# A change to a kernel

A Trainium2 kernel in raw Bass. Each change is traced through the code before it is run; then its result is given, and at the end why.

## The inputs

From the reference program:

~~~python
D_MODEL = 1024
BATCH = 1
SEQ = 2048
DEPTH = 2
DEC_BATCH = 1
DEC_SEQ = 32
PAST_LEN = 256
CHUNK = 64
N_EVEN = (DEPTH + 1) // 2
N_ODD = DEPTH // 2
EPS = 1e-6
HEAD_DIM = 64
N_HEADS = 8
N_KV_HEADS = 2
Q_PER_KV = N_HEADS // N_KV_HEADS
ATTN_WIDTH = N_HEADS * HEAD_DIM
KV_WIDTH = N_KV_HEADS * HEAD_DIM
WINDOW = 128
WIN_CHUNKS = WINDOW // CHUNK
ROPE_THETA = 10000.0
NEG_INF = -1e30
SSM_WIDTH = 512
SSM_GROUP = 16
SSM_GROUPS = SSM_WIDTH // SSM_GROUP
SSM_STATE = 64
DT_MIN = 1e-3
DT_MAX = 1e-1
CONV_WIDTH = D_MODEL
CONV_K = 3
EVEN_IN = 2 * ATTN_WIDTH + 2 * KV_WIDTH + 2 * SSM_WIDTH
EVEN_SPLITS = [ATTN_WIDTH, ATTN_WIDTH + KV_WIDTH, ATTN_WIDTH + 2 * KV_WIDTH, 2 * ATTN_WIDTH + 2 * KV_WIDTH, 2 * ATTN_WIDTH + 2 * KV_WIDTH + SSM_WIDTH]
MIX_WIDTH_EVEN = ATTN_WIDTH + SSM_WIDTH
ODD_IN = 4 * CONV_WIDTH
kernel_name = 'chunk_causal_swa_s5_shortconv_step'
~~~

The reference program's inputs, by name, type and shape:

~~~text
x_prompt: float32 [1, 2048, 1024]
x_sample: float32 [1, 32, 1024]
c_prompt: float32 [1, 1024]
c_sample: float32 [1, 1024]
cache_attn_k: float32 [1, 1, 128, 2, 64]
cache_attn_v: float32 [1, 1, 128, 2, 64]
state_ssm_re: float32 [1, 1, 32, 64]
state_ssm_im: float32 [1, 1, 32, 64]
state_conv: float32 [1, 1, 2, 1024]
norm_g: float32 [2, 1024]
w_ada: float32 [2, 1024, 3072]
b_ada: float32 [2, 3072]
w_in_even: float32 [1, 1024, 2304]
attn_sinks: float32 [1, 8]
ssm_a_re: float32 [1, 32, 64]
ssm_a_im: float32 [1, 32, 64]
ssm_log_step: float32 [1, 32]
ssm_b_re: float32 [1, 32, 64, 16]
ssm_b_im: float32 [1, 32, 64, 16]
ssm_c_re: float32 [1, 32, 16, 64]
ssm_c_im: float32 [1, 32, 16, 64]
ssm_d: float32 [1, 512]
w_glu: float32 [1, 512, 1024]
b_glu: float32 [1, 1024]
w_out_even: float32 [1, 1024, 1024]
w_in_odd: float32 [1, 1024, 4096]
conv_w: float32 [1, 3, 1024]
w_out_odd: float32 [1, 1024, 1024]
final_g: float32 [1024]
~~~

## The kernel

This version passes the check below. Parts that the changes do not touch are left out, as marked.

~~~python
from contextlib import ExitStack
import numpy as np
import concourse.bass as bass
from concourse import mybir
F32 = mybir.dt.float32
F32R = mybir.dt.float32r
BF16 = mybir.dt.bfloat16
ALU = mybir.AluOpType
ACT = mybir.ActivationFunctionType
AX = mybir.AxisListType
P = 128
D = 1024
KT = D // P
SEQ = 2048
DEC = 32
PAST = 256
NBLK = 4
TB = SEQ // NBLK
# ... lines 19 to 27 left out
NQ = GROUPS // 2
# ... lines 29 to 34 left out
CHUNKS = ([f"u{i}" for i in range(4)] + ["k", "v", "xr0", "xi0", "xr1", "xi1"]
          + [f"q{i}" for i in range(4)] + [f"ga{i}" for i in range(4)]
# ... lines 37 to 42 left out
PAIRS = ([f"u{i}" for i in range(4)] + ["k", "v", "q0", "q1", ("xr0", "xi0"), ("xr1", "xi1"), "q2", "q3"]
         + [f"ga{i}" for i in range(4)]
# ... lines 45 to 47 left out
PAIR_OF = {c: i for i, p in enumerate(PAIRS) for c in (p if isinstance(p, tuple) else (p,))}
WIDE = [c for c in SPLIT if c != "v" and c not in ("u0", "u1", "u2", "u3")]
WCOLS = (DEC + TB) // 2
# ... lines 51 to 63 left out
class Stream:
    def __init__(self, nc, ctx, name, n, tp, psum, full, index):
# ... lines 66 to 69 left out
        self.prompt = name == "p"
        self.psum, self.full = psum, full
        NT = self.NT
        self.count = {
            "x_loaded": 16, "rope_loaded": 16, "y_stored": 16,
            "squared0": 8, "squared1": 8, "squared2": 8, "summed0": 6, "summed1": 6, "summed2": 6,
            "mean0": 1, "mean1": 1, "mean2": 1, "rstd0": 1, "rstd1": 1, "rstd2": 1,
            "diag0": 1, "diag1": 1, "diag2": 1, "scaled0": 8, "scaled1": 8, "y_ready": 8,
            "h_hi0": 8, "h_hi1": 8, "h0": 8, "h1": 8, "g_hi0": 8, "g_hi1": 8, "g0": 8, "g1": 8, "u_used": 3,
            "u_copied": NT, "u_moved": 16 * NT, "u_grouped": 1, "u_turned": 4, "kv_kept": 2, "v_ready": 1,
            "cos_part": 5, "swapped": 5, "sin_part": 5, "roped": 5,
# ... lines 81 to 88 left out
        shared = [("squared", ["squared0", "squared1", "squared2"]), ("summed", ["summed0", "summed1", "summed2"]),
                  ("mean", ["mean0", "mean1", "mean2"]), ("rstd", ["rstd0", "rstd1", "rstd2"]),
                  ("diag", ["diag0", "diag1", "diag2"]), ("scaled", ["scaled0", "scaled1", "y_ready"]),
# ... lines 92 to 105 left out
        self.rises, self.sem = {}, {}
        for sem_name, events in shared + [(k, [k]) for k in self.count if k not in {e for _, es in shared for e in es}]:
            handle = ctx.enter_context(nc.semaphore(f"{name}_{sem_name}"))
            total = sum(self.count[e] for e in events)
            for i, e in enumerate(events):
# ... lines 111 to 114 left out
    def order(self):
# ... lines 116 to 119 left out
        rows = lambda l: (f"nb{l}", [("y_ready" if l == 2 else f"scaled{l}", 8)])
        rotated = lambda i: (f"q{i}", [("cos_part", i + 2), ("swapped", i + 2)])
        first = 0 if self.prompt else 1
        names = [(first, *sums(0)), (first, *rows(0))]
        for blk in range(1, (NBLK if self.prompt else 1) + 1):
            last = not self.prompt or blk == NBLK
# ... lines 126 to 129 left out
            now = [("k", [("cos_part", 1), ("swapped", 1)]), ("v", [("v_ready", 1)]), rotated(0), rotated(1)]
# ... lines 131 to 133 left out
            now += [(f"ga{i}", [("gate", i + 1)]) for i in range(4)]
# ... lines 135 to 156 left out
    def wide(self, blk, name):
        return name in WIDE and (not self.prompt or blk == NBLK)
    def take(self, pe, blk, name):
        b, _, held = self.uses[blk, name]
        for S, b0, freed in held:
# ... lines 162 to 186 left out
    def wait(self, eng, blk, what, k):
        total, before = self.rises[what]
        eng.wait_ge(self.sem[what], blk * total + before + k)
def last_order():
    each = lambda who, names: [(who, n) for n in names]
    now = each("p", [f"u{t}" for t in range(4)]) + [("s", "u0"), ("p", "nc2-"), ("p", "nb2-")]
    now += [("w", "k"), ("p", "v"), ("s", "v"), ("w", "q0"), ("w", "q1")]
    now += [(S, f"ut{a}") for S in "ps" for a in range(4)]
    now += [(S, f"x{r}{h}") for h in range(2) for r in "ri" for S in "ps"]
    now += each("w", ["q2", "q3"] + [f"ga{i}" for i in range(4)])
# ... lines 197 to 210 left out
def plan(prompt, sample):
    held, filled = [[] for _ in range(8)], [0] * 8
    by = {"p": prompt, "s": sample}
    for S in (prompt, sample):
        S.uses, S.freed = {}, {}
    def use(S, blk, name, b, holders):
        filled[b] += 1
        S.uses[blk, name] = b, filled[b], holders
    for S in (prompt, sample):
        for n, (blk, name, freed) in enumerate(S.order()):
            S.freed[blk, name] = freed
            if (S.prompt and blk < NBLK and (NBLK - 1, "nc2") != (blk, name) != (NBLK - 1, "nb2")) \
# ... lines 223 to 227 left out
    for who, name in last_order():
        if who == "w":
# ... lines 230 to 232 left out
            use(sample, 1, name, b, [])
            use(prompt, NBLK, name, b + 1, holders)
            held[b] = [(S, blk, S.freed[blk, name]) for S, blk in ((prompt, NBLK), (sample, 1))]
            held[b + 1] = held[b][:1]
            at += 2
        else:
            S, b = by[who], at % 8
            blk = 1 if who == "s" else NBLK - 1 if name.endswith("-") else NBLK
# ... lines 241 to 243 left out
def encoder(nc, vec, bc, d_skip, consts, mask, rope, xs, w_ada, w_dense, caches, outs):
    y_out, k_out, v_out, hre_out, him_out, conv_out = outs
    ctx = ExitStack()
    with ctx:
        def sb(name, shape, dt=F32):
            return ctx.enter_context(nc.sbuf_tensor(name, shape, dt))
        def sem(name):
            return ctx.enter_context(nc.semaphore(name))
        banks = ctx.enter_context(nc.psum_tensor("banks", [P, 8 * 512], F32))
        psum = [banks[:, 512 * i:512 * (i + 1)] for i in range(8)]
        full = [sem(f"bank{i}_full") for i in range(8)]
        prompt = Stream(nc, ctx, "p", TB, P, banks, full, 0)
        sample = Stream(nc, ctx, "s", DEC, DEC, banks, full, 1)
        plan(prompt, sample)
# ... lines 258 to 273 left out
        cos_t = sb("cos_t", [P, NQ, TB // L])
        sin_t = sb("sin_t", [P, NQ, TB // L])
# ... lines 276 to 280 left out
        hh_wide = sb("hh", [P, KT, DEC + TB], F32R)
        hl_wide = sb("hl", [P, KT, DEC + TB], F32R)
        for S in (prompt, sample):
# ... lines 284 to 286 left out
            at = slice(DEC, DEC + TB) if S.prompt else slice(0, DEC)
# ... lines 288 to 306 left out
        S = prompt
        S.ut = sb("p_ut", [P, 4, 512])
        S.q = S.ut[:, :, :]
        work = sb("work", [P, NQ * 9 * CH])
        half = S.ut[:, :, :].rearrange("p a b -> p (a b)")
        S.wk = [work[:, 0:TB * 2], work[:, TB * 2:TB * 4], half[:, 0:TB * 2], half[:, TB * 2:TB * 4]]
        pp_mem = sb("pp_mem", [P, NH * S.KW + NQ * 9 * CH])
        p_mem, pT_mem = pp_mem[:, 0:NH * S.KW], pp_mem[:, NH * S.KW:NH * S.KW + 2 * NH * P]
        S.p = p_mem.rearrange("p (h w) -> p h w", h=NH)
        S.pT = pT_mem.rearrange("p (k h n) -> p k h n", k=2, h=NH)
        S.im = [p_mem[:, 0:NQ * S.NC], p_mem[:, NQ * S.NC:2 * NQ * S.NC]]
        for S in (prompt, sample):
            S.uj = pp_mem[S.u0:S.u0 + S.NC, 0:L * 512].rearrange("p (j m) -> p j m", j=L)
        S = prompt
        S.yc = p_mem[:, 0:2 * TB].rearrange("p (a n) -> p a n", a=2)
        S.pb = pT_mem[:, 0:2 * (TB + 2)].rearrange("p (a n) -> p a n", a=2)
        S.sq = pT_mem[:, 0:2 * TB].rearrange("p (a n) -> p a n", a=2)
        S.sum = pT_mem[:, 2 * TB:3 * TB]
        S.diag = pT_mem[:, 3 * TB:4 * TB].rearrange("p (t n) -> p t n", t=S.NT)
        S.x_early = u_rows[:, :, :]
        S.norm = [(S.x_early, work[:, 0:2 * TB].rearrange("p (a n) -> p a n", a=2), work[:, 2 * TB:3 * TB],
                   work[:, 3 * TB:4 * TB].rearrange("p (t n) -> p t n", t=S.NT))] + [(S.x, S.sq, S.sum, S.diag)] * 2
        S = sample
        at = NH * S.KW
        S.q = sb("s_q", [P, 4, S.N])
        S.ut = work[:, 0:512].rearrange("p (a b) -> p a b", a=4)
        s_wk = sb("s_wk", [P, 4 * NQ * S.NC])
        S.wk = [s_wk[:, i * NQ * S.NC:(i + 1) * NQ * S.NC] for i in range(4)]
        S.p = work[0:S.TP, 0:at].rearrange("p (h w) -> p h w", h=NH)
        S.pT = work[:, at:at + 2 * NH * S.TP].rearrange("p (k h n) -> p k h n", k=2, h=NH)
        S.im = [sb(f"s_im{i}", [P, NQ * S.NC])[:, :] for i in range(2)]
        S.yc = s_wk[:, 0:2 * S.N].rearrange("p (a n) -> p a n", a=2)
        S.pb = s_wk[:, 2 * S.N:4 * S.N + 4].rearrange("p (a n) -> p a n", a=2)
        S.sq = S.im[0].rearrange("p (a n) -> p a n", a=2)
        S.sum = S.im[1][:, 0:S.N]
        S.diag = S.im[1][:, S.N:2 * S.N].rearrange("p (t n) -> p t n", t=1)
        S.norm = [(S.x, S.sq, S.sum, S.diag)] * 3
# ... lines 344 to 418 left out
        def split_lo(pool, blk, name):
# ... lines 420 to 423 left out
            hi, lo = parts(blk, name)
            pool.tensor_tensor(lo, raw(n), hi.bitcast(F32), ALU.subtract).then_inc(split, 1)
# ... lines 426 to 430 left out
        def streams_of(b):
            return [(prompt, b)] + ([(sample, 1)] if b == NBLK else [])
# ... lines 433 to 449 left out
        def _(sp):
# ... lines 451 to 453 left out
            for dst, src in ((ident[:, :], consts[0]), (bc_in, bc),
                             (d_in, d_skip), (mask_in, mask),
                             (sample.x[:, :, :], xs[1]), (sample.rope[:, :, :], rope[1]),
                             (sample.kT[:, 0:WINDOW], caches[0]), (sample.v[:, 0, :], caches[1]),
                             (sample.tail[:, :, :],
# ... lines 459 to 491 left out
                    i = int(name[3])
                    src = glu_scratch[i:i + 2].rearrange("a p m -> p a m")
                elif name.startswith("xr"):
                    at = SLOT * int(name[2])
                    src = scratch[0].rearrange("p (a m) -> p a m", a=2)[:, :, at:at + SLOT]
                else:
                    at = SLOT * int(name[5])
                    src = scratch[1:3, :, at:at + SLOT].rearrange("a p m -> p a m")
                sp.dma_start(pair[:, s, :, :].bitcast(F32), src).then_inc(pair_in[s], 16)
            def load_x(blk):
                sp.dma_start(prompt.x[:, :, :], xs[0][:, :, blk * TB - TB:blk * TB])\
                    .then_inc(prompt.sem["x_loaded"], 16)
            def load_rope(blk):
                sp.dma_start(prompt.rope[:, :, :], rope[0][:, :, blk * TB - TB:blk * TB])\
                    .then_inc(prompt.sem["rope_loaded"], 16)
            def store_y(S, b):
                S.wait(sp, b, "y_ready", 8)
                dst = y_out[0][:, :, b * TB - TB:b * TB] if S.prompt else y_out[1]
                sp.dma_start(dst, S.g[:, :, :]).then_inc(S.sem["y_stored"], 16)
            def next_rope(blk, held):
                if held == "out0_0" and blk < NBLK:
                    prompt.wait(sp, blk, "roped", 5)
                    load_rope(blk + 1)
            for n in (NEARLY, NEARLY + 1):
                load_raw(n)
            sp.wait_ge(filled, 7)
            for j in range(L):
                sp.dma_start(intra_stage[CH * j:CH * j + CH, :, CH * j:P], kt_rows[:, :, 0:P - CH * j])\
                    .then_inc(kt_moved, 16)
            for i, held in enumerate(PAIRS + [None] * 3):
                if held == "q2":
                    sp.wait_ge(kt_moved, 16 * L)
                    sp.dma_start(scratch[1], intra_stage).then_inc(scratch_out, 16)
                elif held == "ga2":
                    for j in range(4):
                        sp.dma_start(glu_scratch[j], w_dense[DENSE.index(f"glu{j}")]).then_inc(kt_moved, 16)
                elif held == ("intra0", "cout0"):
                    sp.wait_ge(scratch_out, 48)
                    load_x(1)
                if isinstance(held, tuple):
                    load_pair(1, held)
                elif held and SPLIT.index(held) >= NEARLY + NRAW:
                    load_raw(SPLIT.index(held))
                if held == "u1":
                    sp.wait_ge(ada_turned, NROW)
                    load_rope(1)
                next_rope(1, held)
                if i >= 3 and not isinstance(PAIRS[i - 3], tuple):
                    store_parts(SPLIT.index(PAIRS[i - 3]))
            for blk in range(2, NBLK + 1):
                for held in PAIRS:
                    load_pair(blk, held)
                    if held == "q1":
                        store_y(prompt, blk - 1)
# ... lines 546 to 553 stand in the diff
                S.wait(sp, b, "v_ready", 1)
                sp.dma_start(v_out[i], S.v[0:S.TP, S.NT, :]).then_inc(outputs, 16)
                S.wait(sp, b, "tail_kept", 8)
                sp.dma_start(conv_out[i], S.tail[:, :, :]).then_inc(outputs, 16)
            for S, b in ((prompt, NBLK), (sample, 1)):
                S.wait(sp, b, "h_re", 3)
# ... lines 560 to 567 stand in the diff
            c_in = v("c").rearrange("p (k s) -> p k s", k=KT)
            def ada_chunk(i):
                j = i // 4
                pe.wait_ge(raw_in[i % NADASLOT], 16 * (i // NADASLOT + 1))
                for k in range(2):
                    mm = pe.matmul(psum[2 + j % 2][0:2, :], c_in[:, 2 * (i % 4) + k, :],
                                   ada_slots[i % NADASLOT][:, 512 * k:512 * k + 512],
                                   start=(i % 4 == 0 and k == 0), stop=(i % 4 == 3 and k == 1))
                mm.then_inc(ada_used, 1)
            def ada_turn(j):
                pe.wait_ge(ada_rows, j + 1)
                for m in range(4):
                    at = 2 * (4 * j + m)
                    mm = pe.transpose(psum[5][:, at:at + 2], ada_row[:, j % 2, m * P:(m + 1) * P], ident[0:2, 0:2])
                mm.then_inc(ada_turned, 1)
            def b_powers(n):
                if n == 0:
                    pe.wait_ge(dve_built, B_POWERS)
                if n >= 2:
                    pe.wait_ge(prep_free, n - 1)
                src = powers if n < 4 else powers_im
                for a in range(4):
                    q = 4 * (n % 4) + a
                    mm2 = pe.transpose(psum[n % 2][:, a * P:(a + 1) * P],
                                       src[:, q, :, :].rearrange("p j c -> p (j c)"), ident[:, :])
                mm2.then_inc(prep_full, 1)
            def toeplitz_rows(m):
                if m == 0:
                    pe.wait_ge(dve_built, C_POWERS)
                pe.wait_ge(prep_free, 8 + 2 * m)
                for a in range(4):
                    q = 4 * m + a
                    for c, (w, x) in enumerate(((powers, cpow), (powers_im, cpow_im))):
                        for gg in range(2):
                            rows = slice(HD * gg, HD * gg + HD)
                            mm = pe.matmul(psum[gg][0:CH, a * P:(a + 1) * P], w[rows, q, L - 1, :],
                                           x[rows, q, 0:L, :].rearrange("p j c -> p (j c)"), start=(c == 0),
                                           stop=(c == 1))
                            if a == 3 and c == 1:
                                mm.then_inc(prep_full, 1)
            pe.wait_ge(vec_loaded, 16)
            for i in range(NADA - 4):
                ada_chunk(i)
                if i == 3:
                    pe.wait_ge(const_loaded, NCONST)
                if i % 4 == 3 and i > 4:
                    ada_turn(i // 4 - 1)
                if B_STEPS <= i < B_STEPS + 4:
                    b_powers(2 * (i - B_STEPS))
                    b_powers(2 * (i - B_STEPS) + 1)
                elif C_STEPS <= i < C_STEPS + 4:
                    toeplitz_rows(i - C_STEPS)
            def three(o, stationary, moving, first, last):
                (ah, al), (bh, bl) = stationary, moving
# ... lines 622 to 627 left out
            def project(blk, names, streams, ready=None, freed=None):
                S, w, o = prompt, [], []
                for k in range(KT):
# ... lines 631 to 633 left out
                    for n, name in enumerate(names):
# ... lines 635 to 637 left out
                        hi, lo = [x[:, k, :] for x in w[n]]
                        if blk < NBLK:
                            mm = three(o[n][:, 0:S.N], (hi, lo), (S.hh[:, k, :], S.hl[:, k, :]), k == 0, k == KT - 1)
# ... lines 641 to 643 left out
                        for step, (x, h) in enumerate(((hi, hh_wide), (hi, hl_wide), (lo, hh_wide))):
                            for half in range(2):
# ... lines 646 to 648 left out
                                if k == KT - 1 and step == 2:
                                    mm.then_inc((prompt if half else sample).fills(NBLK if half else 1, name), 1)
# ... lines 651 to 656 left out
            def norm_sums(S, blk, l):
# ... lines 658 to 660 left out
                for part, x in enumerate((total, sq[:, (KT - 1) % 2, :])):
# ... lines 662 to 726 left out
            def run_block(blk, streams, last=False):
# ... lines 728 to 782 left out
                for name in ["q2", "q3"] + [f"ga{i}" for i in range(4)]:
# ... lines 784 to 828 left out
                for i in range(4):
                    w = weights(chunk(pe, blk, f"glu{i}"), 4)
                    for S, b in streams(blk):
                        for part, name in enumerate((f"gl{i}", f"a{i}")):
# ... lines 833 to 862 left out
            norm_sums(sample, 1, 0)
# ... lines 864 to 868 left out
            norm_rows(sample, 1, 0)
            for blk in range(1, NBLK + 1):
                run_block(blk, streams_of, last=blk == NBLK)
        @block.scalar
        def _(act):
# ... lines 874 to 912 left out
            act.dma_start(prompt.g[:, :, :], xs[0][:, :, 0:TB]).then_inc(prompt.sem["x_early"], 16)
# ... lines 914 to 949 left out
            def swap(S, b, use, n):
                o = S.read(act, b, use)
                if n >= 2:
                    S.wait(act, b, "roped", n - 1)
                for a in range(4):
                    to, fr = 32 * a, 32 * (a ^ 1)
                    ins = act.activation(S.sw[to:to + 32, n % 2, :], o[fr:fr + 32, 0:S.N], ACT.Copy)
                ins.then_inc(S.sem["swapped"], 1)
            def exps(S, b, t):
                for j in range(4):
                    o = S.read(act, b, f"s{t}_{j}")
                    S.wait(act, b, "neg_max", 4 * t + j + 1)
                    if t > 0 and j == 0:
                        S.wait_full(act, b, f"pt{t - 1}_3")
                    for a in range(2):
                        h = 2 * j + a
                        ins = act.activation(S.p[0:S.TP, h, :], o[0:S.TP, 256 * a:256 * a + S.KW], ACT.Exp,
                                             bias=S.st[0:S.TP, 1, h:h + 1], scale=HD ** -0.5,
                                             accum_out=S.st[0:S.TP, 2, h:h + 1])
                    ins.then_inc(S.sem["exped"], 1)
                    if j % 2:
                        S.wait(act, b, "sink_in", t + 1)
                        at = slice(2 * j - 2, 2 * j + 2)
                        act.activation(S.st[0:S.TP, 4, at], S.st[0:S.TP, 3, at], ACT.Exp)\
                            .then_inc(S.sem["sink_exp"], 1)
            def turned(S, b, t):
                for a in range(2):
                    o = S.read(act, b, f"pt{t}_{2 * a}")
                    if t > 0:
                        S.wait_full(act, b, f"o{t - 1}")
                    act.activation(S.pT[:, 0, 4 * a:4 * a + 4, :],
                                   o[:, 0:4 * S.TP].rearrange("p (i n) -> p i n", i=4), ACT.Copy)\
                        .then_inc(S.sem["pt_act"], 1)
            def gate_tanh(S, b, use, n):
                o = S.read(act, b, use)
                if n >= 2:
                    S.wait(act, b, "gate", n - 1)
                elif n == 0:
                    S.wait(act, b, "roped", 5)
                act.activation(S.t1[:, n % 2, :], o[:, 0:S.N], ACT.Tanh, scale=0.5).then_inc(S.sem["tanh_gate"], 1)
            def run_block(blk, streams, last=False):
                hi = lambda name: split_hi(act, blk, name, streams)
                hi("v")
                for S, b in streams(blk):
                    chunks = S.TP // L
                    for t in range(S.NT):
                        o = S.read(act, b, f"u{t}")
                        act.activation(ut(S, t), o[0:S.TP, :], ACT.Copy).then_inc(S.sem["u_copied"], 1)
                    if S.prompt and blk > 1:
                        prompt.wait_full(act, blk - 1, "nb2")
                    for t in range(S.NT):
                        S.wait(act, b, "u_copied", t + 1)
                        act.dma_start(S.uj[t * chunks:(t + 1) * chunks, :, :], ut(S, t))\
                            .then_inc(S.sem["u_moved"], 16)
                for S, b in streams(blk):
                    swap(S, b, "k", 0)
                hi("q0")
                hi("q1")
                for S, b in streams(blk):
                    swap(S, b, "q0", 1)
                hi("q2")
                hi("q3")
                for S, b in streams(blk):
                    swap(S, b, "q1", 2)
                for name, i in (("ga0", None), ("ga1", 2), ("ga2", 3), ("ga3", None)):
                    hi(name)
                    for S, b in streams(blk):
                        if i:
                            swap(S, b, f"q{i}", 1 + i)
                for i in range(4):
                    for S, b in streams(blk):
                        gate_tanh(S, b, f"ga{i}", i)
                for c in range(4):
                    for S, b in streams(blk):
                        for a in (2 * c, 2 * c + 1):
                            o = S.read(act, b, f"y{a}")
                            act.activation(
                                S.u[:, :, 4 * a * CH:4 * (a + 1) * CH].rearrange("n i (g c) -> n g i c", g=4),
                                o[0:S.NC, :].rearrange("n (g i c) -> n g i c", g=4, i=L),
                                ACT.Gelu_apprx_tanh).then_inc(S.sem["gelu"], 1)
                    if c == 2:
                        hi("gs0")
                        hi("gs1")
                for t in range(4):
                    for S, b in streams(blk):
                        if S.prompt and t == 0:
                            exps(S, b, 0)
                    if t < 2:
                        hi(f"gs{t + 2}")
                    for S, b in streams(blk):
                        gate_tanh(S, b, f"gs{t}", 4 + t)
                    for S, b in streams(blk):
                        if S.prompt:
                            turned(S, b, t)
                            if t + 1 < S.NT:
                                exps(S, b, t + 1)
                        elif t == 0:
                            exps(S, b, 0)
                        elif t == 1:
                            turned(S, b, 0)
                for S, b in streams(blk):
                    for k in range(4):
                        round_mixed(S, b, 0, k)
                for i in range(4):
                    for S, b in streams(blk):
                        o = S.read(act, b, f"gl{i}")
                        if i >= 1:
                            S.wait(act, b, "mixed_s", i)
                        else:
                            S.wait(act, b, "gate", 8)
                        act.activation(S.t1[:, 0, :], o[:, 0:S.N], ACT.Tanh, scale=0.5, bias=bglu_half[:, i:i + 1])\
                            .then_inc(S.sem["glu_parts"], 1)
                        o = S.read(act, b, f"a{i}")
                        act.activation(S.t1[:, 1, :], o[:, 0:S.N], ACT.Identity, scale=0.25,
                                       bias=bglu_quarter[:, i:i + 1]).then_inc(S.sem["glu_parts"], 1)
                        if i >= 1:
                            round_mixed(S, b, 0, 3 + i)
                    if i < 2:
                        hi(f"out0_{i}")
                for S, b in streams(blk):
                    round_mixed(S, b, 0, 7)
                for i in range(8):
                    if i < 7:
                        hi(f"out0_{i + 2}" if i < 6 else "c0")
                    for S, b in streams(blk):
                        square(S, b, 1, [i])
                hi("hv0")
# ... lines 1077 to 1079 left out
                if not last:
                    prompt.wait_full(act, blk, "yt3")
                    act.dma_start(prompt.x_early, xs[0][:, :, blk * TB:blk * TB + TB])\
                        .then_inc(prompt.sem["x_early"], 16)
                for i in range(KT):
                    if not last and i > 0:
                        square(prompt, blk, 0, (0, 1) if i == 1 else (i,))
                    hi(f"g{i}")
# ... lines 1088 to 1092 left out
                    hi(f"b{i}")
                    hi(f"c{i + 1}" if i < 7 else "out1_0")
# ... lines 1095 to 1100 left out
                    hi(f"hv{i + 1}" if i < 7 else "out1_1")
# ... lines 1102 to 1104 left out
                for i in range(8):
                    if i < 6:
                        hi(f"out1_{i + 2}")
                    if i == 6 and not last:
                        shift(prompt, blk, 0)
                    for S, b in streams(blk):
                        square(S, b, 2, [i])
            square(sample, 1, 0)
            square(prompt, 0, 0, range(4))
            copy_rows((9,))
            square(prompt, 0, 0, range(4, KT))
            for name in ("u0", "u1", "u2", "u3"):
                split_hi(act, 1, name, streams_of)
            copy_rows((10, 11))
            act.wait_ge(prep_done, 2)
            shift(prompt, 0, 0)
            split_hi(act, 1, "k", streams_of)
            shift(sample, 1, 0)
            for blk in range(1, NBLK + 1):
                run_block(blk, streams_of, last=blk == NBLK)
        @block.gpsimd
        def _(pool):
            for dst, value in ((ones[:, :], 1.0), (half_exp[:, :], -0.5), (intra_stage, 0.0),
                               (prompt.kT[:, TB:TB + WINDOW], 0.0), (prompt.v[:, prompt.NT, :], 0.0),
                               (prompt.last[:, :, :], 0.0), (prompt.tail[:, :, :], 0.0)):
                pool.memset(dst, value).then_inc(filled, 1)
            pool.wait_ge(filled, 7)
            for S in (prompt, sample):
                for what, n in S.count.items():
                    if what not in S.unprimed:
                        pool.sem_inc(S.sem[what], n)
            pool.sem_inc(prep_done, 1)
            def add_squares(S, b, l, k):
                if k in (0, KT - 1):
                    return
                sq, total = S.norm[l][1:3]
                S.wait(pool, b, f"squared{l}", k + 1)
                if k > 1:
                    S.wait(pool, b, f"summed{l}", k - 1)
                before = sq[:, 0, :] if k == 1 else total
                pool.tensor_tensor(total, before, sq[:, k % 2, :], ALU.add).then_inc(S.sem[f"summed{l}"], 1)
            def inverse_root(S, b, l):
                S.wait(pool, b, f"mean{l}", 1)
                pool.tensor_tensor(S.rcol[0:S.TP, 1, 0:S.NT], S.rcol[0:S.TP, 0, 0:S.NT], half_exp[0:S.TP, 0:S.NT],
                                   ALU.pow).then_inc(S.sem[f"rstd{l}"], 1)
            def rotate(S, b, n, dst):
                S.wait(pool, b, "swapped", n + 1)
                if S.prompt:
                    S.wait(pool, b, "rope_loaded", 16)
                sw = S.sw[:, n % 2, :]
                pool.tensor_tensor(sw, sw, S.rope[:, 1, :], ALU.mult).then_inc(S.sem["sin_part"], 1)
                S.wait(pool, b, "sin_part", n + 1)
                S.wait(pool, b, "cos_part", n + 1)
                pool.tensor_tensor(dst, S.t1[:, n % 2, :], sw, ALU.add).then_inc(S.sem["roped"], 1)
            def run_block(blk, streams, last=False):
                lo = lambda name: split_lo(pool, blk, name)
                lo("v")
                for S, b in streams(blk):
                    if S.prompt:
                        S.wait(pool, b, "kv_kept", 2)
                    rotate(S, b, 0, S.kT[:, WINDOW:WINDOW + S.N])
                for name in ("q0", "q1", "q2", "q3", "ga0"):
                    lo(name)
                for half in range(2):
                    for S, b in streams(blk):
                        n = NQ * S.NC // 2
                        S.wait(pool, b, "x_turned", half + 1)
                        at = slice(half * n, half * n + n)
                        pool.tensor_tensor(S.wk[0][:, at], S.wk[0][:, at], S.wk[1][:, at], ALU.add)\
                            .then_inc(S.sem["x_tilde"], 1)
                        pool.tensor_tensor(S.wk[2][:, at], S.wk[2][:, at], S.wk[3][:, at], ALU.subtract)\
                            .then_inc(S.sem["x_tilde"], 1)
                lo("ga1")
                for S, b in streams(blk):
                    S.wait(pool, b, "scanned", 2)
                    view = lambda x: x.rearrange("p (q n) -> p q n", q=NQ)
                    pool.tensor_tensor(view(S.im[0]), view(S.wk[3]), cos_t[:, :, 0:S.NC], ALU.mult)
                    pool.tensor_tensor(view(S.im[1]), view(S.wk[1]), sin_t[:, :, 0:S.NC], ALU.mult)\
                        .then_inc(S.sem["im_parts"], 1)
                    S.wait(pool, b, "im_parts", 1)
                    for gg in range(2):
                        rows = slice(HD * gg, HD * gg + HD)
                        pool.tensor_tensor(S.H[HD:P, gg::2, 1:S.NC + 1], view(S.im[0])[rows], view(S.im[1])[rows],
                                           ALU.add).then_inc(S.sem["h_im"], 1)
                        S.wait(pool, b, "h_im", gg + 1)
                    pool.tensor_tensor(S.last[:, 1, :], view(S.im[0])[:, :, S.NC - 1], view(S.im[1])[:, :, S.NC - 1],
                                       ALU.add).then_inc(S.sem["h_im"], 1)
                for i, name in enumerate((None, "ga2", "ga3", None)):
                    for S, b in streams(blk):
                        if i == 0:
                            S.wait(pool, b, "h_re", 3)
                        rotate(S, b, 1 + i, S.q[:, i, :])
                    if name:
                        lo(name)
                for name in ("gs0", "gs1", "gs2", "gs3"):
                    lo(name)
                for i in range(8):
                    lo(f"out0_{i}")
                    if i >= 2:
                        for S, b in streams(blk):
                            add_squares(S, b, 1, i - 2)
                lo("c0")
                for k in (6, 7):
                    for S, b in streams(blk):
                        add_squares(S, b, 1, k)
                for S, b in streams(blk):
                    inverse_root(S, b, 1)
                lo("hv0")
                for i in range(KT):
                    if not last and i > 0:
                        for k in (0, 1) if i == 1 else (i,):
                            add_squares(prompt, blk, 0, k)
                    for name in (f"g{i}", f"b{i}") + ((f"c{i + 1}", f"hv{i + 1}") if i < 7 else ("out1_0", "out1_1")):
                        lo(name)
                    for S, b in streams(blk):
                        S.wait(pool, b, "gate_b", i + 1)
                        S.wait(pool, b, "conv_step", 3 * i + 3)
                        pool.tensor_tensor(S.g[:, i, :], S.t1[:, i % 2, :], S.yc[:, i % 2, :], ALU.mult)\
                            .then_inc(S.sem["mixed_c"], 1)
                if not last:
                    inverse_root(prompt, blk, 0)
                for i in range(8):
                    if i < 6:
                        lo(f"out1_{i + 2}")
                    for S, b in streams(blk):
                        add_squares(S, b, 2, i)
                for S, b in streams(blk):
                    inverse_root(S, b, 2)
            for k in range(KT):
                add_squares(sample, 1, 0, k)
            for name in ("u0", "u1", "u2", "u3"):
                split_lo(pool, 1, name)
            for S, b in ((prompt, 0), (sample, 1)):
                inverse_root(S, b, 0)
            pool.wait_ge(ada_used, NADA)
            pool.memset(prompt.H[:, :, prompt.NC], 0.0).then_inc(filled, 1)
            pool.wait_ge(prep_done, 2)
            split_lo(pool, 1, "k")
            for blk in range(1, NBLK + 1):
                run_block(blk, streams_of, last=blk == NBLK)
        @block.vector
        def _(dve):
            step = [0]
            def fire(ins):
                step[0] += 1
                ins.then_inc(prep_dve, 1)
            def settle():
                dve.wait_ge(prep_dve, step[0])
            def do(ins):
                fire(ins)
# ... lines 1255 to 1327 left out
            for r, src in enumerate((cpow, cpow_im)):
# ... lines 1329 to 1335 left out
            while n < TB // L:
# ... lines 1337 to 1342 left out
            for S in (prompt, sample):
                do(dve.tensor_copy(S.coef[:, :, :], decay[:, :].unsqueeze(2).to_broadcast([P, NQ, S.NC])))
            settle()
            for S in (prompt, sample):
# ... lines 1347 to 1378 left out
            def output(S, b, k):
                o = S.read(dve, b, "nb2")
                dve.scalar_tensor_tensor(out=S.g[:, k, :], in0=S.x[:, k, :], scalar=v("final_g")[:, k:k + 1],
                                         in1=o[:, 0:S.N], op0=ALU.mult, op1=ALU.mult).then_inc(S.sem["y_ready"], 1)
# ... lines 1383 to 1398 left out
            def shared_read(S, b, what, k):
                if S.prompt and b < NBLK:
                    S.wait(dve, b, what, k)
                else:
                    prompt.wait(dve, NBLK, what, k)
                    sample.wait(dve, 1, what, k)
            def cos_part(S, b, use, n):
                o = S.read(dve, b, use)
                if S.prompt:
                    S.wait(dve, b, "rope_loaded", 16)
                if n >= 2:
                    S.wait(dve, b, "roped", n - 1)
                shared_read(S, b, "swapped", n + 1)
                dve.tensor_tensor(S.t1[:, n % 2, :], o[:, 0:S.N], S.rope[:, 0, :], ALU.mult)\
                    .then_inc(S.sem["cos_part"], 1)
            def turn_inputs(S, b, half):
# ... lines 1415 to 1421 left out
                for i, (x, t) in enumerate(((xr, cos_t), (xi, sin_t), (xi, cos_t), (xr, sin_t))):
# ... lines 1423 to 1450 left out
            def gate(S, b, use, n):
                if S.prompt and n == 0:
                    S.wait(dve, b - 1, "y_stored", 16)
# ... lines 1454 to 1465 left out
                    dve.scalar_tensor_tensor(out=S.st[0:S.TP, 1, at], in0=S.st[0:S.TP, 0, at], scalar=-HD ** -0.5,
                                             in1=nsink[0:S.TP, at], op0=ALU.mult, op1=ALU.min)\
                        .then_inc(S.sem["neg_max"], 1)
                if S.prompt and t == 0:
                    dve.tensor_copy(mask_k[:, 0, :], mask_k[:, 1, :]).then_inc(S.sem["mask_set"], 1)
                S.wait(dve, b, "neg_max", 4 * t + 4)
                dve.tensor_tensor(S.st[0:S.TP, 3, :], S.st[0:S.TP, 1, :], v("sinks")[0:S.TP, :], ALU.add)\
                    .then_inc(S.sem["sink_in"], 1)
            def normalise(S, b, t):
                for half in range(2):
                    at, n = slice(4 * half, 4 * half + 4), 2 * t + half + 1
                    S.wait(dve, b, "sink_exp", n)
                    dve.tensor_tensor(S.st[0:S.TP, 5, at], S.st[0:S.TP, 2, at], S.st[0:S.TP, 4, at], ALU.add)\
                        .then_inc(S.sem["den"], 1)
                    S.wait(dve, b, "den", n)
                    dve.reciprocal(S.st[0:S.TP, 6, at], S.st[0:S.TP, 5, at]).then_inc(S.sem["rden"], 1)
                    S.wait(dve, b, "rden", n)
                    dve.tensor_tensor(S.p[0:S.TP, at, :], S.p[0:S.TP, at, :],
                                      S.st[0:S.TP, 6, at].unsqueeze(2).to_broadcast([S.TP, HPK, S.KW]), ALU.mult)\
                        .then_inc(S.sem["normed"], 1)
            def turned(S, b, t):
                rows = S.KW - P
                for a in range(2):
                    o = S.read(dve, b, f"pt{t}_{2 * a + 1}")
                    dve.tensor_copy(S.pT[0:rows, 1, 4 * a:4 * a + 4, :],
                                    o[0:rows, 0:4 * S.TP].rearrange("p (i n) -> p i n", i=4))\
                        .then_inc(S.sem["pt_dve"], 1)
            def mix(S, b, t):
                o = S.read(dve, b, f"o{t}")
                at = S.g[:, 0:4, t * S.TP:(t + 1) * S.TP]
                dve.scalar_tensor_tensor(out=at, in0=o[:, 0:4 * S.TP].rearrange("p (i n) -> p i n", i=4), scalar=0.5,
                                         in1=at, op0=ALU.mult, op1=ALU.mult).then_inc(S.sem["mixed_a"], 1)
            def residual(S, b, l, i):
                o = S.read(dve, b, f"out{l}_{i}")
                if S.prompt and l == 0 and i == 0:
                    S.wait(dve, b, "x_loaded", 16)
                dve.scalar_tensor_tensor(out=S.x[:, i, :], in0=o[:, 0:S.N],
                                         scalar=mod[:, l, 16 + i, S.index:S.index + 1], in1=S.x[:, i, :],
                                         op0=ALU.mult, op1=ALU.add).then_inc(S.sem[f"x{l + 1}_ready"], 1)
            def run_block(blk, streams, last=False):
                for S, b in streams(blk):
                    if S.prompt:
                        dve.tensor_copy(S.kT[:, 0:WINDOW], S.kT[:, S.N:S.N + WINDOW]).then_inc(S.sem["kv_kept"], 1)
                        dve.tensor_copy(S.v[:, 0, :], S.v[:, S.NT, :]).then_inc(S.sem["kv_kept"], 1)
                    cos_part(S, b, "k", 0)
                    o = S.read(dve, b, "v")
                    if S.prompt:
                        S.wait(dve, b, "kv_kept", 2)
                    dve.tensor_copy(S.v[0:S.TP, 1:, :], o[0:S.TP, 0:S.NT * P].rearrange("p (t n) -> p t n", t=S.NT))\
                        .then_inc(S.sem["v_ready"], 1)
                for S, b in streams(blk):
                    S.wait(dve, b, "u_moved", 16 * S.NT)
                    if S.prompt and b == 1:
# ... lines 1519 to 1533 stand in the diff
                for S, b in streams(blk):
                    recurrence(S, b)
                for i in range(2, 4):
                    for S, b in streams(blk):
                        cos_part(S, b, f"q{i}", 1 + i)
                for i in range(4):
                    for S, b in streams(blk):
                        gate(S, b, f"ga{i}", i)
                for t in range(4):
                    for S, b in streams(blk):
                        if S.prompt:
                            if t == 0:
                                maxima(S, b, 0)
                            normalise(S, b, t)
                        elif t == 1:
                            normalise(S, b, 0)
                    for S, b in streams(blk):
                        gate(S, b, f"gs{t}", 4 + t)
                    for S, b in streams(blk):
                        if S.prompt:
                            turned(S, b, t)
                            if t + 1 < S.NT:
                                maxima(S, b, t + 1)
                            mix(S, b, t)
                        elif t == 0:
                            maxima(S, b, 0)
                        elif t == 1:
                            turned(S, b, 0)
                        elif t == 2:
                            mix(S, b, 0)
                for S, b in streams(blk):
                    for i in range(4):
                        o = S.read(dve, b, f"yt{i}")
                        dve.tensor_copy(S.yT[:, i, :].rearrange("p (n j) -> p j n", j=L),
                                        o[:, 0:S.N].rearrange("p (j n) -> p j n", j=L)).then_inc(S.sem["y_turned"], 1)
                for S, b in streams(blk):
                    split_mixed(S, b, 0, range(4))
                for i in range(4):
                    for S, b in streams(blk):
                        S.wait(dve, b, "glu_parts", 2 * i + 1)
                        dve.scalar_tensor_tensor(out=S.g[:, 4 + i, :], in0=S.t1[:, 0, :], scalar=1.0,
                                                 in1=S.g[:, 4 + i, :], op0=ALU.add, op1=ALU.mult)\
                            .then_inc(S.sem["glu_gate"], 1)
                        S.wait(dve, b, "glu_gate", i + 1)
                        S.wait(dve, b, "glu_parts", 2 * i + 2)
                        dve.tensor_tensor(S.g[:, 4 + i, :], S.g[:, 4 + i, :], S.t1[:, 1, :], ALU.mult)\
                            .then_inc(S.sem["mixed_s"], 1)
                        if i >= 1:
                            split_mixed(S, b, 0, [3 + i])
                for S, b in streams(blk):
                    split_mixed(S, b, 0, [7])
                for i in range(8):
                    for S, b in streams(blk):
# ... lines 1587 to 1637 left out
            for r, name in enumerate(("h0_re", "h0_im")):
                do(dve.tensor_copy(sample.last[:, r, :], v(name)))
                for gg in range(2):
                    do(dve.tensor_copy(sample.H[HD * r:HD * r + HD, gg::2, sample.NC], v(name)[HD * gg:HD * gg + HD]))
# ... lines 1642 to 1651 left out
            for S, b in ((prompt, 0), (sample, 1)):
                mean(S, b, 0)
            for S, b in ((prompt, 0), (sample, 1)):
# ... lines 1655 to 1667 left out
            for S, b in ((prompt, 0), (sample, 1)):
                for k in range(KT + 1):
                    scale(S, b, 0, k)
            for blk in range(1, NBLK + 1):
                run_block(blk, streams_of, last=blk == NBLK)
def _layout(inputs):
# ... lines 1674 to 1703 left out
    dense = ({f"u{i}": flat(zu[2 * P * i:2 * P * (i + 1)]) for i in range(4)} | {"k": flat(zk), "v": flat(zv)}
             | tiles("q", heads(zq.T).T) | tiles("ga", heads(zga.T).T) | tiles("gs", zgs)
# ... lines 1706 to 1735 left out
def kernel(**inputs):
# ... lines 1737 to 1747 left out
    hi = [out("hi0", P, NQ), out("hi1", P, NQ)]
    cv = [out("cv0", P, KT, 2), out("cv1", P, KT, 2)]
    encoder(nc, t["vec"], t["bc"], t["d"], t["ident"], t["mask"], [t["rope0"], t["rope1"]], [t["x0"], t["x1"]],
            t["ada"], t["dense"], [t["k_cache"], t["v_cache"]], (y, k, v, hr, hi, cv))
# ... lines 1752 to 1759 left out
~~~

## The check

Each version is built for the chip and then run in the instruction-level simulator with its race detector on. The run must end, and the outputs must be finite and agree with the reference within bounds. A version can fail by a data race, a semaphore race, a deadlock, NaN or inf, wrong values, a read of memory that it has not written, or a refusal by the build. The simulator fills memory that was never written with NaN and refuses most reads of bytes that still belong to an earlier tile.

## Change 1, to the kernel above

~~~diff
--- before.py
+++ after.py
@@ -546,8 +546,6 @@
                         load_x(blk)
                     next_rope(blk, held)
             for S, b in ((prompt, NBLK), (sample, 1)):
-                store_y(S, b)
-            for S, b in ((prompt, NBLK), (sample, 1)):
                 i = S.index
                 S.wait(sp, b, "roped", 5)
                 sp.dma_start(k_out[i], S.kT[:, S.N + WINDOW - S.TP:S.N + WINDOW]).then_inc(outputs, 16)
@@ -560,8 +558,13 @@
                 sp.dma_start(hre_out[S.index], S.last[:, 0, :]).then_inc(outputs, 16)
                 S.wait(sp, b, "h_im", 3)
                 sp.dma_start(him_out[S.index], S.last[:, 1, :]).then_inc(outputs, 16)
+            for k in range(0, KT, 2):
+                prompt.wait(sp, NBLK, "y_ready", k + 2)
+                sp.dma_start(y_out[0][:, k:k + 2, NBLK * TB - TB:NBLK * TB], prompt.g[:, k:k + 2, :])\
+                    .then_inc(prompt.sem["y_stored"], 16)
+            store_y(sample, 1)
             sp.wait_ge(outputs, 160)
-            prompt.wait(sp, NBLK, "y_stored", 16)
+            prompt.wait(sp, NBLK, "y_stored", 64)
             sample.wait(sp, 1, "y_stored", 16)
         @block.tensor
         def _(pe):
@@ -1519,15 +1522,16 @@
                         dve.wait_ge(kt_moved, 16 * L)
                     dve.tensor_copy(S.ug.rearrange("n g (j c) -> n g j c", j=L),
                                     S.uj.rearrange("n j (g c) -> n g j c", g=GROUPS)).then_inc(S.sem["u_grouped"], 1)
-                for i in range(2):
-                    for S, b in streams(blk):
-                        cos_part(S, b, f"q{i}", 1 + i)
+                for S, b in streams(blk):
+                    cos_part(S, b, "q0", 1)
                 for S, b in streams(blk):
                     for a in range(4):
                         o = S.read(dve, b, f"ut{a}")
                         dve.tensor_copy(S.uT[:, 8 * a:8 * a + 8, :],
                                         o[:, 0:8 * S.NC].rearrange("p (g n) -> p g n", g=8))\
                             .then_inc(S.sem["u_turned"], 1)
+                for S, b in streams(blk):
+                    cos_part(S, b, "q1", 2)
                 for half in range(2):
                     for S, b in streams(blk):
                         turn_inputs(S, b, half)
~~~

### Trace

1. The diff by hunk.
- SP hunk 1: drops the early `store_y(S, b)` loop for prompt block 4 and sample block 1. It touches `g`, `y_out`, `y_ready` and `y_stored`.
- SP hunk 2: after the `last` stores come four prompt stores of `g[:, k:k+2, :]`, each adding 16 to prompt `y_stored`, then `store_y(sample, 1)`. The final prompt wait goes from 16 to 64.
- DVE hunk: `cos_part` for q1 moves from before the `ut{a}` copies to after them. It touches `t1[:, 0, :]`, the PSUM banks of q1 and ut, `cos_part` and `u_turned`.

2. Does the number 64 fit `y_stored`? `wait` computes `blk * total + before + k`, with total 16, so the new wait asks for 4*16 + 64 = 128 (before 0, if the event has its own semaphore). The old wait asked for 80, which is 16 primed, 48 from blocks 1 to 3, and 16 from block 4. The new increments give 16 + 48 + 64 = 128. No wait falls between the four new DMAs on this semaphore. The other user is `S.wait(dve, b - 1, "y_stored", 16)`, at most 3*16 + 16 = 64, reached before any of the four is issued. The Trainium skill's DMA page warns that partial counts from DMAs in flight can mix, but only the full total is awaited here. The count closes.

3. Are the quarter stores ordered after their data? `output` writes `S.g[:, k, :]` and increments `y_ready` once per k. The waits ask for k + 2 = 2, 4, 6, 8. The old wait for 8 was the last of the same run, and in the last block no `scale` for layer 0 of a next block belongs to it. The first store reads g rows 0 and 1 while DVE may write row 2, which is disjoint; the last reads rows 6 and 7 after count 8. Source and destination are both [P, 2, 512], and the columns are 1536:2048. Sound.

4. The k, v, conv and state stores now issue earlier. Do their own waits cover them? `roped` 5 follows the rotation of k, and the head copy of `kT` is at block start. `v_ready` 1 covers `S.v`. `h_im` 3 follows the pool write of `S.last[:, 1, :]`. The writers behind `tail_kept` 8 and `h_re` 3 are in omitted lines, but each wait names a completed event. `outputs` counts 6 + 4 = 10 DMAs, hence 160. Nothing wrong shows.

5. Now the DVE move. Data first: `cos_part(S, b, "q1", 2)` writes `t1[:, 0, :]` after `roped` 1, and needs `swapped` 3. The ACT swap of q1 needs `roped` 1 and the q1 bank, not the ut copies. Pool's rotation of q1 comes later and waits for `cos_part` 3. The contents are unaffected. What remains is whether a ut bank needs q1 released first.

6. Who releases the bank of q1? `rotated = lambda i: (f"q{i}", [("cos_part", i + 2), ("swapped", i + 2)])`, so for i = 1 both events must reach 3. `take` walks `for S, b0, freed in held` before PE may fill a bank.

7. Blocks 1 to 3, prompt alone: the printed DVE and PE sequence is q1, then ut0 to ut3, which puts the four ut uses one to four places after q1 if the rotation is plain. With eight banks none returns to the bank of q1. The rotation's branch for these blocks is partly omitted, but a four-place distance is below eight. DVE then copies ut0 to ut3 and reaches q1. These blocks proceed.

8. Block 4 uses `last_order`. Its printed start is p u0, u1, u2, u3, s u0, p nc2-, p nb2-, then w k, p v, s v, w q0, w q1, then `[(S, f"ut{a}") for S in "ps" for a in range(4)]`. That last item is eight uses: p ut0 to ut3, then s ut0 to ut3. A "w" use takes two banks, `b` for sample and `b + 1` for prompt, and `at += 2`; a single use takes `at % 8`.

9. By hand, taking the count from 0: u0 to u3 at 0 to 3, s u0 4, nc2- 5, nb2- 6. A pair must be adjacent, so with even alignment k starts at 8 and has banks 0 and 1; p v has 2, s v 3; q0 has 4 and 5; q1 has 6 and 7. Then p ut0 to ut3 take 0, 1, 2, 3 and s ut0 to ut3 take 4, 5, 6, 7. So s ut2 lands on bank 6 and s ut3 on bank 7, the q1 pair.

10. Does that rest on the omitted alignment lines? Let q1 have banks x and x+1. The next eight single uses cover x+2 to x+9, and modulo 8 the last two are x and x+1 for any x. The allocation start and the padding before q1 do not matter. The lines at 241 to 243 are not shown, but `at % 8` is printed and nothing printed skips a bank.

11. What does PE await for s ut2? The sample bank of q1 holds `held[b] = [(S, blk, S.freed[blk, name]) for S, blk in ((prompt, NBLK), (sample, 1))]`. So PE must see `cos_part` 3 and `swapped` 3 of prompt block 4 and of sample block 1 before filling bank x with s ut2.

12. What does DVE do in block 4 after the change? It runs q0 for prompt and sample, copies p ut0 to ut3, then takes sample: `o = S.read(dve, b, "ut0")`, ut1, ut2. The read of ut2 waits until that bank is filled by s ut2. DVE issues in order, and `cos_part(S, b, "q1", 2)` for either stream stands behind this loop, so `cos_part` stays at 2 in both.

13. The cycle: PE waits for `cos_part` 3 before s ut2; DVE waits for s ut2 before the instruction that raises `cos_part` to 3. Could another engine raise it? Only `cos_part` on DVE increments it, besides the initial priming, which is already in the block base. In the former order q1 was read before any ut copy, so the banks came free in time. ACT can complete its swap, and that does not help.

14. Weighing: the SP hunks hold. The DVE move holds for blocks 1 to 3 and closes a PE/DVE wait cycle in block 4, on every schedule, since both queues are in order. No race or bad value comes before it. Forecast: a hang in the last block at the sample's ut2.

Verdict before the run: it deadlocks (chance of passing: 4 in 100).

### Result

The version deadlocked.

~~~text
DeadlockException: Deadlock detected!
simulate(): machine quiescent with 19 timeline(s) still parked — deadlock:
  core 0 I-14330: parked on SemWait { wait: SyncWait { sync_type: semaphore, id: 101, ant_name: Some("bank1_full"), wait_mode: sem_ge_imm, wait_value: Some(73), wait_reg: None }, receive_overhead_ns: 4 }
  core 0 I-15599: parked on SemWait { wait: SyncWait { sync_type: semaphore, id: 121, ant_name: Some("p_recurrence"), wait_mode: sem_ge_imm, wait_value: Some(54), wait_reg: None }, receive_overhead_ns: 35 }
  core 0 I-18034: parked on SemWait { wait: SyncWait { sync_type: semaphore, id: 106, ant_name: Some("bank6_full"), wait_mode: sem_ge_imm, wait_value: Some(4), wait_reg: None }, receive_overhead_ns: 7 }
[cut]
~~~

## Trying a fix

Step 13 found this cycle. `bank6_full` at 4 is likely DVE's read of sample `ut2`, which step 9 put on bank 6; the message prints no engine, and is cut. A repair must read q1 in both streams before any sample ut copy, yet may stay behind the prompt's.

~~~diff
--- before.py
+++ after.py
@@ -1531,6 +1531,7 @@
                                         o[:, 0:8 * S.NC].rearrange("p (g n) -> p g n", g=8))\
                             .then_inc(S.sem["u_turned"], 1)
-                for S, b in streams(blk):
-                    cos_part(S, b, "q1", 2)
+                    if S.prompt:
+                        for T, c in streams(blk):
+                            cos_part(T, c, "q1", 2)
                 for half in range(2):
                     for S, b in streams(blk):
~~~

The prompt's ut copies use the four banks before q0 and q1, so they need no q1 release. Then both `cos_part` counts reach 3, and PE may fill sample `ut2` and `ut3`. ACT's `swapped` 3 never needed a ut copy. Counts are unchanged, and blocks 1 to 3 keep the order of the change. The remaining risk is the four quarter stores, which the hang kept from running; their total of 128 and their `y_ready` waits look right. Chance of passing: 91 in 100.

The patched version passed the check.

The run confirms that the wait cycle is gone and that the SP stores pass alongside it; the patched version was not run on a chip. The patch cures the fault. In block 4 it gives up q1 behind the sample's copies. "before any sample ut copy" is too strict: the sample's `ut0` and `ut1` fall on q0's pair, so only `ut2` and `ut3` need q1 first. That `swapped` 3 needs no ut copy rested partly on left-out lines.

## Why change 1 failed

The rule comes from the code's `held` and `freed` bookkeeping: PE fills a bank only after every stream listed for it has released its former use, so DVE may not place such a release behind a read of the new use. Before the change, q1 was read in both streams ahead of all ut copies. The waits are real semaphore waits, and the Trainium skill's page on debugging hangs lists unsatisfiable waits as a cause, so a chip would hang too (not run).

The trace in hindsight. The forecast of a deadlock was right. Steps 8 to 13 decided it.

Step 7 is false in its premise "With eight banks": waits of 73 on bank 1 and 4 on bank 6 show that the early blocks did not cycle evenly over all eight. The exact number is not printed. The conclusion for those blocks stands, since the message's counts fit block 4, and the patched version, which keeps their order, passed.

Step 7 also calls the PE sequence of those blocks printed, but the lines that place the ut uses in it are left out. Step 9 rests on an assumed start and alignment. `bank6_full` agrees with it, and step 10 frees the argument from that start. The hang had left the SP stores of steps 2 to 4 untested; the patched version keeps them and passes, though no run tested them alone.

To carry over. When a read that releases a PSUM bank moves behind other reads on the same in-order engine, count the bank rotation in every block, the last and its two-bank uses included, and check that none of the reads now ahead needs a bank which the moved read frees.
